# A change to a kernel

A Trainium2 kernel in raw Bass. Each change is traced through the code before it is run; then its result is given, and at the end why.

## The inputs

From the reference program:

~~~python
D_MODEL = 1024
BATCH = 1
SEQ = 512
DEPTH = 1
DEC_BATCH = 1
DEC_SEQ = 512
PAST_LEN = 128
N_META = 16
D_MIX = D_MODEL
RMS_EPS = 1e-6
DA_HEADS = 4
DA_WIDTH = D_MIX // 2
DA_V_DIM = DA_WIDTH // DA_HEADS
DA_QK_DIM = DA_V_DIM // 2
ROPE_DIM = DA_QK_DIM // 4
ROPE_THETA = 500000.0
Q_BLOCK = 128
ML_WIDTH = D_MIX - DA_WIDTH
ML_HEADS = 4
ML_HEAD_DIM = ML_WIDTH // ML_HEADS
CHUNK = 64
CONV_W = 3
NEG_BIG = -1e30
OFF_DA_Q = 0
OFF_DA_K = OFF_DA_Q + DA_WIDTH
OFF_DA_V = OFF_DA_K + DA_WIDTH
OFF_ML_QK = OFF_DA_V + DA_WIDTH
OFF_ML_V = OFF_ML_QK + 2 * ML_WIDTH
OFF_ML_O = OFF_ML_V + ML_WIDTH
OFF_GATES = OFF_ML_O + ML_WIDTH
N_GATES = 4 * ML_HEADS
D_IN = OFF_GATES + N_GATES
N_EXPERTS = 16
CAP_FACTOR = 2
D_FF_EXPERT = 2816
kernel_name = "hymba_diffattn_mlstm_ec_encoder"
_drawn_inputs = setup_inputs
def setup_inputs(seed: int = 0) -> dict:
    key = jax.random.key(seed)
    ks = jax.random.split(key, 24)
    nrm = lambda k, s: jax.random.normal(k, s, jnp.float32)
    bi = 0.1 * nrm(ks[5], (DEPTH, 2, ML_HEADS))
    bf = jnp.linspace(3.0, 6.0, ML_HEADS, dtype=jnp.float32)[None, None] + 0.1 * nrm(ks[6], (DEPTH, 2, ML_HEADS))
    b_gates = jnp.concatenate([bi[:, 0], bf[:, 0], bi[:, 1], bf[:, 1]], axis=-1)
    return {
        "x_prompt": nrm(ks[0], (BATCH, SEQ, D_MODEL)),
        "x_sample": nrm(ks[1], (DEC_BATCH, DEC_SEQ, D_MODEL)),
        "meta": nrm(ks[2], (N_META, D_MODEL)),
        "g_mix": 1.0 + 0.1 * nrm(ks[3], (DEPTH, D_MODEL)),
        "w_in": nrm(ks[4], (DEPTH, D_MODEL, D_IN)) * D_MODEL ** -0.5,
        "b_gates": b_gates,
        "conv_w": nrm(ks[7], (DEPTH, CONV_W, 2 * ML_WIDTH)) * CONV_W ** -0.5,
        "g_q": 1.0 + 0.1 * nrm(ks[8], (DEPTH, DA_QK_DIM)),
        "g_k": 1.0 + 0.1 * nrm(ks[9], (DEPTH, DA_QK_DIM)),
        "lam_q1": 0.1 * nrm(ks[10], (DEPTH, DA_QK_DIM)),
        "lam_k1": 0.1 * nrm(ks[11], (DEPTH, DA_QK_DIM)),
        "lam_q2": 0.1 * nrm(ks[12], (DEPTH, DA_QK_DIM)),
        "lam_k2": 0.1 * nrm(ks[13], (DEPTH, DA_QK_DIM)),
        "g_da_out": 1.0 + 0.1 * nrm(ks[14], (DEPTH, DA_V_DIM)),
        "g_ml_out": 1.0 + 0.1 * nrm(ks[15], (DEPTH, ML_HEAD_DIM)),
        "w_out": nrm(ks[16], (DEPTH, D_MIX, D_MODEL)) * D_MIX ** -0.5,
        "g_ffn": 1.0 + 0.1 * nrm(ks[17], (DEPTH, D_MODEL)),
        "w_router": nrm(ks[18], (DEPTH, D_MODEL, N_EXPERTS)) * D_MODEL ** -0.5,
        "w_gate": nrm(ks[19], (DEPTH, N_EXPERTS, D_MODEL, D_FF_EXPERT)) * D_MODEL ** -0.5,
        "w_up": nrm(ks[20], (DEPTH, N_EXPERTS, D_MODEL, D_FF_EXPERT)) * D_MODEL ** -0.5,
        "w_down": nrm(ks[21], (DEPTH, N_EXPERTS, D_FF_EXPERT, D_MODEL)) * D_FF_EXPERT ** -0.5,
    }
def setup_inputs(seed=0):
    import zlib
    import numpy as np
    out = dict(_drawn_inputs(seed))
    spreads = {}
    factors = {}
    for name, (base, spread) in spreads.items():
        noise = np.random.default_rng([zlib.crc32(name.encode()), seed]).standard_normal(out[name].shape)
        drawn = base * np.exp(spread * noise) if base else spread * noise
        out[name] = __import__('jax').numpy.asarray(drawn.astype(out[name].dtype))
    for name, factor in factors.items():
        out[name] = (out[name] * factor).astype(out[name].dtype)
    return out
~~~

## The kernel

This version passes the check below. Parts that the changes do not touch are left out, as marked.

~~~python
import math
from contextlib import ExitStack
import concourse.bass as bass
from concourse import mybir
from concourse.alu_op_type import AluOpType as ALU
F32 = mybir.dt.float32
F32R = mybir.dt.float32r
BF16 = mybir.dt.bfloat16
U32 = mybir.dt.uint32
ACT = mybir.ActivationFunctionType
AX = mybir.AxisListType
P = 128
N_META = 16
SEQ = 512
G = 2
# ... lines 16 to 20 left out
HEADS = 4
# ... lines 22 to 29 left out
N_EXP = 16
# ... lines 31 to 36 left out
NZ = len(ZROWS)
# ... lines 38 to 94 left out
def build(nc, x_meta, x_prompt, x_sample, g_mix, w_in, b_gates, conv_w, g_q, g_k, lams, g_da, g_ml,
          w_out, g_ffn, w_router, w_gate, w_up, w_down, rope_cos, rope_sin, out, xn_rows, zv_rows, stages=5):
    with ExitStack() as ctx:
# ... lines 98 to 125 left out
        h_whole, h_lo = h_map.both("h", [P, KD, TZ])
        w_map = Map(nc, base, A_V, A_QK)
        w_hi, w_whole, w_lo = zip(*[(w_map(f"w_hi{i}", [P, 2, 512], F32R), *w_map.both(f"w{i}", [P, 2, 512])) for i in range(NW)])
        fifth = Map(nc, base, A_V + NW * A_SLOT, A_QK)
        v_maps = [Map(nc, base, A_V, A_V + NW * A_SLOT)] * 4 + [fifth]
        v_hi, v_whole, v_lo = zip(*[(m(f"vw_hi{i}", [P, 2, VW[i]], F32R), *m.both(f"vw{i}", [P, 2, VW[i]]))
                                    for i, m in enumerate(v_maps)])
        mixT, mix_lo = Map(nc, base, A_HT, A_W).both("mixT", [P, KD, G * T])
        qk_map = Map(nc, base, A_Q, A_V)
        qT, q_lo = qk_map.both("qT", [P, HEADS, TZ])
        kT, k_lo = qk_map.both("kT", [P, HEADS, TZ])
        act_step, dve_step, pool_step = ((sem(f"{name}_step"), [0]) for name in ("act", "dve", "pool"))
        mv_loaded, mix_loaded = sem("mv_loaded"), sem("mix_loaded")
        pad_clear = sem("pad_clear")
        spr = [Map(nc, base, A_W + 8 * T * i, A_S)(f"spr{i}", [P, 2 * T]) for i in range(2)]
        spr_loaded = [sem(f"spr_loaded{i}") for i in range(2)]
        unit_rows = zv_rows[0].rearrange("r d -> (r d)")[0:16 * T].rearrange("(u n) -> u n", u=8)
        col_done, col_ready, rows_ready, rows_stored = (sem(n) for n in "col_done col_ready rows_ready rows_stored".split())
        def load_spr(sp, u):
            sp.dma_start(spr[u % 2][:], unit_rows[u:u + 1, :].to_broadcast([P, 2 * T])).then_inc(spr_loaded[u % 2], 16)
        mix_rows = xn_rows[0:P * HEADS * G * T // D, :].rearrange("r d -> (r d)").rearrange("(p h t) -> p h t", p=P, h=HEADS)
        MO = Map(nc, base, A_MO, A_MV)("MO", [P, NZ, HALF])
        MV = Map(nc, base, A_MV, A_QK)("MV", [P, NZ, HEADS, HD + 1])
        MQK = Map(nc, base, A_QK, A_END)("MQK", [P, 2 * HEADS, G, T])
        ps = ctx.enter_context(nc.psum_tensor("ps", [P, 8, 512], F32))
        psf = ps[:].rearrange("p b n -> p (b n)")
        def banks(a, rows=P):
            return psf[0:rows, 512 * a:]
        block = ctx.enter_context(nc.Block())
        zT_done, zp_ready, cy_ready, mqk_ready = (sem(s) for s in "zT_done zp_ready cy_ready mqk_ready".split())
        project(nc, locals())
        head_map = Map(nc, base, A_QK, A_END)
        wo_a, wo_a_lo = head_map.both("wo_a", [P, 2 * HEADS, G, T])
        wo_a_hi = Map(nc, base, A_QK, A_END)("wo_a_hi", [P, 2 * HEADS, G, T], F32R)
        row_bytes = D * 4
        pw1 = A_Q + NC5 * (T + P) * 4
        raw_at = {4: A_SPARE, 5: A_SPARE + row_bytes, 6: A_Q + 2 * row_bytes, 7: pw1}
        hi_at = {4: A_Q, 5: A_Q + row_bytes, 6: A_SPARE - 2 * 2 * T * 4, 7: pw1 + row_bytes}
        wo_raw, wo_low_t, wo_high_t = {}, {}, {}
        for k in range(KD):
            if k < HEADS:
                wo_high_t[k], wo_raw[k], wo_low_t[k] = (x[:, k::HEADS, half, 0:512] for x, half in ((wo_a_hi, 0), (wo_a, 1), (wo_a_lo, 1)))
            else:
                whole, low = Map(nc, base, raw_at[k], A_END).both(f"wo{k}", [P, 2, 512])
                wo_raw[k], wo_low_t[k] = whole[:], low[:]
                wo_high_t[k] = Map(nc, base, hi_at[k], A_END)(f"wo_hi{k}", [P, 2, 512], F32R)[:]
        wo_loaded = [sem(f"wo_loaded{k}") for k in range(KD - 1)]
        wo_loaded.insert(5, wo_loaded[4])
        wo_high, wo_low = sem("wo_high"), sem("wo_low")
        s_done, p_ready, ew_ready, n_done, n_read = (sem(f"m_{s}") for s in "s_done p_ready ew_ready n_done n_read".split())
        hT_read, r_ready, o_done, x2_ready = (sem(s) for s in "hmT_read r_ready o_done x2_ready".split())
        x2_stored = [sem(f"x2_stored{i}") for i in range(2)]
# ... lines 178 to 183 stand in the diff
            if k in (4, 5, 6):
                act.wait_ge(n_done, 35)
            if k == 6:
                act.wait_ge(ew_ready, 35)
# ... lines 188 to 197 stand in the diff
        o_rows = [2 * N_META if g is None else P for g, _ in o_chunks]
        o_col = [0 if g is None else mixcol(g, c) for g, c in o_chunks]
        def high_mix(act, i):
            at = slice(o_col[i], o_col[i] + o_rows[i])
            nc.scalar.activation(mix_hi[i % 2][:, :, 0:o_rows[i]], mixT[:, :, at], ACT.Copy).then_inc(mix_high, 1)
        def low_mix(pool, i):
            at = slice(o_col[i], o_col[i] + o_rows[i])
            pool.wait_ge(mix_high, i + 1)
            nc.gpsimd.tensor_tensor(mix_lo[:, :, at], mixT[:, :, at], mix_hi[i % 2][:, :, 0:o_rows[i]].bitcast(F32),
                                    ALU.subtract).then_inc(mix_low, 1)
        turn_hm = None
        if stages >= 3:
            turn_hm = mlstm(nc, locals())
        if stages >= 4:
            late = Map(nc, base, rows_at, A_Q)
            AFF = late("AFF", [P, NC5, G * N_EXP])
            loaded = [sem(f"piece_loaded{i}") for i in range(NR)]
            raw = weight_ring(nc, locals())
            project_out(nc, locals())
        if stages >= 5:
            experts(nc, locals())
def rms_rstd(nc, step, ss, rstd, n, eps):
    step(nc.scalar.activation(rstd, ss, ACT.Ln, bias=eps, scale=1.0 / n))
    return nc.scalar.activation(rstd, rstd, ACT.Exp, scale=-0.5)
def chained(eng, steps):
    sem, count = steps
    def step(ins):
        count[0] += 1
        ins.then_inc(sem, 1)
        eng.wait_ge(sem, count[0])
    return step
def project(nc, e):
    ident, causal, cos2, sin2, gq, gk, gda, gml, cols = (e[k] for k in "ident causal cos2 sin2 gq gk gda gml cols".split())
    lamv, lam, bgate, eps, gz, gates, rowt, colt, em = (e[k] for k in "lamv lam bgate eps gz gates rowt colt em".split())
    h_whole, h_hi, h_lo, w_whole, w_hi, w_lo = (e[k] for k in "h_whole h_hi h_lo w_whole w_hi w_lo".split())
    v_whole, v_hi, v_lo = (e[k] for k in "v_whole v_hi v_lo".split())
    qT, kT, q_lo, k_lo, MO, MV, MQK = (e[k] for k in "qT kT q_lo k_lo MO MV MQK".split())
    col_done, col_ready, rows_ready, rows_stored, unit_rows = (
        e[k] for k in "col_done col_ready rows_ready rows_stored unit_rows".split())
    zv_rows, mix_rows = e["zv_rows"], e["mix_rows"]
    banks, base, sem = e["banks"], e["base"], e["sem"]
    early = Map(nc, base, A_QK, A_END)
    xin = [early(f"xin{i}", [P, D]) for i in range(3)]
    xs = [early(f"xs{i}", [P, D]) for i in range(2)]
    sq = early("sq", [P, 512])
    qn = [early(f"qn{i}", [P, 512]) for i in range(3)]
    rt = early("rt", [P, 8, ROPE])
    rt2 = early("rt2", [P, 8, ROPE])
    ss = early("ss", [P, 2 * NZ])
    ss8 = early("ss8", [P, 2, 8])
    rowsin = early("rowsin", [32, P])
    heads = Map(nc, base, A_QK, A_END)
# ... lines 250 to 309 left out
    N = len(units)
    TILES = G * NC5
    STEPS = N + 8
# ... lines 313 to 315 left out
    for s in range(N):
# ... lines 317 to 332 left out
    def load_v(sp, v):
        if v < NV:
            sp.wait_ge(z_done, N_QK)
        else:
# ... lines 337 to 339 left out
            elif n < 4:
# ... lines 341 to 442 left out
    def _(pool):
# ... lines 444 to 454 left out
        def low_h(c):
            whole, hi, lo = (x[:, :, ZCOL[c]:ZCOL[c] + ZROWS[c]] for x in (h_whole, h_hi, h_lo))
            pool.wait_ge(h_high, c + 1)
            nc.gpsimd.tensor_tensor(lo, whole, hi.bitcast(F32), ALU.subtract).then_inc(h_low, 1)
        def low_w(u):
            pool.wait_ge(w_high, u + 1)
            w = u % NW
            nc.gpsimd.tensor_tensor(w_lo[w][:], w_whole[w][:], w_hi[w][:].bitcast(F32), ALU.subtract).then_inc(w_low, 1)
        def low_v(v):
            pool.wait_ge(v_high, v + 1)
            lo, whole, hi = (x[v % NV][:, :, 0:width(v // UB)] for x in (v_lo, v_whole, v_hi))
            nc.gpsimd.tensor_tensor(lo, whole, hi.bitcast(F32), ALU.subtract).then_inc(v_low, 1)
# ... lines 467 to 492 left out
        for h in range(HEADS):
            pool.wait_ge(k_high, h + 1)
            nc.gpsimd.tensor_tensor(k_lo[:, h], kT[:, h], k_hi[:, h].bitcast(F32), ALU.subtract).then_inc(k_low, 1)
# ... lines 496 to 514 left out
    def _(pe):
# ... lines 516 to 623 left out
        def turn_out(t):
            R = CROWS[t % NC5]
            pe.wait_ge(on_ready, t + 1)
            pe.wait_ge(aT_read, min(N, 4 * t + 9))
# ... lines 628 to 645 left out
        def turn_gates():
            pe.wait_ge(f_read, NZ)
            pe.wait_ge(s_exp, 2 * N)
# ... lines 649 to 663 left out
        for s in range(STEPS + 3):
            if s < N:
                scores(s)
            if 2 <= s <= N + 1:
                turn(s - 2)
            if s == N:
                turn_gates()
            if 3 <= s <= N + 2:
# ... lines 672 to 676 left out
        for x in range(1, 2 * HEADS + 1):
            if x == 1:
                pe.wait_ge(aT_read, N)
                pe.wait_ge(o_read, TILES)
                pe.wait_ge(f_read, N_F)
            elif x == 2:
# ... lines 683 to 691 left out
    def _(act):
# ... lines 693 to 815 left out
        for s in range(STEPS + 4):
# ... lines 817 to 825 left out
            if s < N:
                softmax(s)
            if 2 <= s <= N + 1:
# ... lines 829 to 877 left out
    def _(dve):
# ... lines 879 to 890 left out
        for u in range(UB):
            dve.wait_ge(w_high, u + 1)
            nc.vector.tensor_tensor(w_lo[u][:], w_whole[u][:], w_hi[u][:].bitcast(F32), ALU.subtract).then_inc(w_low_dve, 1)
# ... lines 894 to 932 left out
        for i in range(N_Z):
# ... lines 934 to 945 left out
            if i == N_QK:
                dve.wait_ge(lam_exp, 2)
                step(nc.vector.tensor_tensor(lam[:, 2:3], lam[:, 1:2], lam[:, 0:1], ALU.subtract))
                step(nc.vector.tensor_scalar(lam[:, 3:4], lam[:, 2:3], -LAM_INIT, None, ALU.add))
        def low_q(h):
            dve.wait_ge(q_high, h + 1)
            nc.vector.tensor_tensor(q_lo[:, h], qT[:, h], q_hi[:, h].bitcast(F32), ALU.subtract).then_inc(q_low, 1)
# ... lines 953 to 983 left out
        for s in range(STEPS):
            if s + 1 < HEADS:
                low_q(s + 1)
            if s < N:
# ... lines 988 to 994 left out
            if 1 <= s <= N:
# ... lines 996 to 1005 left out
        def gate_rows():
            dve.wait_ge(g_exp, 1)
            step(nc.vector.tensor_tensor(gb[:], gb[:], ga[:], ALU.subtract))
            yield
            step(nc.vector.memset(ga[:], 0.0))
            yield
            for d, order in ((0, slice(None)), (1, slice(None, None, -1))):
                step(nc.vector.tensor_tensor_scan(rowt[:, d, order], gb[:, d, order], ga[:, d, order], 0.0, ALU.add, ALU.add))
                yield
                step(nc.vector.tensor_tensor_scan(rowt[:, 4 + d, order], gb[:, d, order], li[:, d, order], 0.0, ALU.add, ALU.max))
                yield
            step(nc.vector.tensor_tensor(rowt[:, 2:4], li, rowt[:, 0:2], ALU.subtract))
            yield
            nc.vector.tensor_tensor(rowt[:, 0:2], rowt[:, 0:2], rowt[:, 4:6], ALU.subtract).then_inc(rows_ready, 1)
            yield
        gate_steps = gate_rows()
        dve.wait_ge(zT_done, 1)
        nc.vector.memset(zp[:, :, 0:1], 0.0)
        nc.vector.memset(zp[:, :, T + 1:T + 2], 0.0).then_inc(const_made, 1)
        gates_magnitude()
        for j in range(2 * HEADS):
            w = [cols[:, 8 * t + j:8 * t + j + 1] for t in range(3)]
            y = cy[j % 2]
            dve.wait_ge(zp_ready, j + 1)
            if j >= 2:
                dve.wait_ge(mqk_ready, j - 1)
            step(nc.vector.tensor_scalar(y[:], zp[:, :, 0:T], w[0], None, ALU.mult))
            step(nc.vector.scalar_tensor_tensor(y[:], zp[:, :, 1:T + 1], w[1], y[:], ALU.mult, ALU.add))
            nc.vector.scalar_tensor_tensor(y[:], zp[:, :, 2:T + 2], w[2], y[:], ALU.mult,
                                           ALU.add).then_inc(cy_ready, 1)
            if j < 4:
                next(gate_steps)
                next(gate_steps)
def mlstm(nc, e):
    ident, causal, gml, colt, em, eps = (e[k] for k in "ident causal gml colt em eps".split())
    mixT, MO, MV, MQK, spr, spr_loaded = (e[k] for k in "mixT MO MV MQK spr spr_loaded".split())
    banks, base, sem = e["banks"], e["base"], e["sem"]
    weights = Map(nc, base, A_Q, A_MO)
    pw = [weights(f"pw{i}", [P, NC5, T + P]) for i in range(2)]
    ew = [weights(f"ew{i}", [P, T + P]) for i in range(2)]
    dg = [weights(f"dg{i}", [P, 2 * T]) for i in range(2)]
    late = Map(nc, base, A_W + 2 * 8 * T, A_S)
    den = [late(f"den{i}", [P, 2]) for i in range(2)]
    sh = late("sh", [P, 2, HEADS])
    hsq = late("hsq", [P, HALF])
    hm = late("hm", [P, NC5, HALF])
    hn = [late(f"hn{i}", [P, HALF]) for i in range(2)]
    s_done, p_ready, ew_ready, n_done, n_read, hT_read = (e[k] for k in "s_done p_ready ew_ready n_done n_read hT_read".split())
    dg_ready = sem("m_dg_ready")
    den_ready, half_ready = (sem(f"m_{s}") for s in "den_ready half_ready".split())
    hsq_ready, sh_ready, hr_ready, hn_ready, hT_done = (
        sem(s) for s in "hsq_ready sh_ready hr_ready hn_ready hmT_done".split())
    act_step, dve_step, pool_step = (e[k] for k in "act_step dve_step pool_step".split())
    units = [(g, h) for g in range(G) for h in range(HEADS)]
# ... lines 1060 to 1067 stand in the diff
    def where(n):
        u, c = divmod(n, NC5)
        return u, c, CROWS[c], CCOL[c]
    def turn_out(pe, o):
        R = CROWS[o % NC5]
        pe.wait_ge(hn_ready, o + 1)
        if o >= 1:
            pe.wait_ge(hT_read, o)
        for h in range(HEADS):
            mm = pe.transpose(banks(7)[:, h * P:h * P + R], hn[o % 2][0:R, h * HD:(h + 1) * HD], ident[0:R, 0:R])
        mm.then_inc(hT_done, 1)
    block = e["block"]
    @block.sync
    def _(sp):
        for c in [*range(1, NZ), 0]:
            if c == 0:
                sp.wait_ge(e["pad_clear"], 4)
            src = e["zv_rows"][1, ZCOL[c]:ZCOL[c] + ZROWS[c], :].rearrange("p (h d) -> p h d", h=HEADS)
            sp.dma_start(MV[0:ZROWS[c], c, :, 0:HD], src).then_inc(e["mv_loaded"], 16)
        sp.dma_start(mixT[:, 0:HEADS], e["mix_rows"]).then_inc(e["mix_loaded"], 16)
        wo_rows = e["w_out"].rearrange("o (k p) (n c) -> (o p) k n c", p=P, n=2)
        def load_wo(k):
            sp.dma_start(e["wo_raw"][k], wo_rows[:, k]).then_inc(e["wo_loaded"][k], 16)
        load_wo(4)
        load_wo(5)
        for u in range(2, len(units)):
            sp.wait_ge(ew_ready, NC5 * (u - 1))
            e["load_spr"](sp, u)
            if u >= 6:
                sp.wait_ge(s_done, NC5 * (u - 1))
                load_wo(u - 6)
        sp.wait_ge(s_done, NC5 * 7)
        load_wo(2)
        sp.wait_ge(n_done, NC5 * 7)
        load_wo(6)
        sp.wait_ge(s_done, NC5 * 8)
        load_wo(3)
        sp.wait_ge(n_done, NC5 * 8)
        load_wo(7)
        sp.wait_ge(e["mix_loaded"], 16)
    @block.tensor
    def _(pe):
        def scores(n):
            u, c, R, t = where(n)
            g, h = units[u]
            if n < 2:
                pe.wait_ge(e["zp_ready"], 2 * HEADS - 1 + n)
            if c == 0 and g == 0:
                pe.wait_ge(e["mqk_ready"], HEADS + h + 1)
            if n >= 2:
                pe.wait_ge(p_ready, n - 1)
            for at, a, b in HALVES:
# ... lines 1120 to 1122 left out
        def sums(n):
# ... lines 1124 to 1129 left out
            if n >= 3:
                pe.wait_ge(n_read, n - 2)
            for d, over in ((0, range(0, c + 1)), (1, range(c, NC5))):
                for s in over:
                    at = t - CCOL[s] if d == 0 else T - CCOL[s] + t
                    mm = pe.matmul(banks(SUMS[n % 3])[:, d * (HD + 1):(d + 1) * (HD + 1)],
                                   pw[u % 2][:, s, at:at + P],
                                   MV[:, zc(g, s), h], start=(s == over[0]), stop=(s == over[-1]))
            mm.then_inc(n_done, 1)
        for s in range(N + NC5):
            if s < N:
                scores(s)
            if 0 <= s - NC5 < N:
                sums(s - NC5)
            if s - 11 in outs:
                turn_out(pe, outs.index(s - 11))
    @block.gpsimd
    def _(pool):
        def mask(u):
            pool.wait_ge(spr_loaded[u % 2], 16 * (u // 2 + 1))
            if u >= 2:
                pool.wait_ge(ew_ready, NC5 * (u - 1))
            for d in range(2):
                nc.gpsimd.tensor_tensor(dg[u % 2][0:N_META, T * d:T * d + N_META], spr[u % 2][0:N_META, T * d:T * d + N_META],
                                        causal[0:N_META, d, 0:N_META], ALU.add)
                to, src = (x[u % 2][:, T * d + N_META:T * (d + 1)].rearrange("p (c n) -> p c n", n=P) for x in (dg, spr))
                ins = nc.gpsimd.tensor_tensor(to, src, causal[:, d].unsqueeze(1).to_broadcast([P, NC5 - 1, P]), ALU.add)
            ins.then_inc(dg_ready, 1)
        def norm_out(o):
            g, c = divmod(o, NC5)
            R = CROWS[c]
            pool.wait_ge(hr_ready, o + 1)
            if o >= 2:
                pool.wait_ge(hT_done, o - 1)
            y = hn[o % 2][0:R, :]
            y4 = y.rearrange("p (h d) -> p h d", h=HEADS)
            x4 = hm[0:R, c].rearrange("p (h d) -> p h d", h=HEADS)
            nc.gpsimd.tensor_tensor(y4, x4, sh[0:R, o % 2].unsqueeze(2).to_broadcast([R, HEADS, HD]),
                                    ALU.mult).then_inc(hg_ready, 1)
        def weigh_gates(c):
            y = MO[0:ZROWS[c], c].rearrange("p (h d) -> p h d", h=HEADS)
            nc.gpsimd.tensor_tensor(y, y, gml[0:ZROWS[c], :].unsqueeze(1).to_broadcast([ZROWS[c], HEADS, HD]), ALU.mult)
        mask(0)
        mask(1)
        pool.wait_ge(e["col_ready"], 1)
        for s in range(LAST):
            u, c = divmod(s, NC5)
            if c == 0 and 1 <= u and u + 1 < len(units):
                mask(u + 1)
            if 0 <= s - 1 < NZ:
                weigh_gates(s - 1)
            if s - 9 in outs:
# ... lines 1182 to 1187 stand in the diff
        act.preload_act_table_set(EXP_LN)
        act.wait_ge(e["col_ready"], 1)
        def weigh(n):
            u, c, R, t = where(n)
            a, w = spr[u % 2], ew[n % 2]
            act.wait_ge(spr_loaded[u % 2], 16 * (u // 2 + 1))
            if n >= 2:
                act.wait_ge(p_ready, n - 1)
            if c < NC5 - 1:
                nc.scalar.activation(w[0:R, R:T - t], a[0:R, t + R:T], ACT.Exp, bias=colt[0:R, 0, c, u:u + 1])
            if c > 0:
                nc.scalar.activation(w[0:R, T - t:T], a[0:R, T:T + t], ACT.Exp, bias=colt[0:R, 1, c, u:u + 1])
            act.wait_ge(dg_ready, u + 1)
            for d in range(2):
                ins = nc.scalar.activation(w[0:R, T * d:T * d + R], dg[u % 2][0:R, T * d + t:T * d + t + R], ACT.Exp,
                                           bias=colt[0:R, d, c, u:u + 1])
            ins.then_inc(ew_ready, 1)
        def halve(n):
            u, c, R, t = where(n)
            h = units[u][1]
            act.wait_ge(den_ready, n + 1)
            if u == HEADS:
                act.wait_ge(hg_ready, c + 1)
            nc.scalar.activation(hm[0:R, c, h * HD:(h + 1) * HD], banks(SUMS[n % 3], R)[:, 0:HD], ACT.Copy,
                                 scale=den[n % 2][0:R, 0:1]).then_inc(half_ready, 1)
        def square_out(o):
            R, c = CROWS[o % NC5], o % NC5
            act.wait_ge(n_read, outs[o] + 1)
            if o >= 1:
                act.wait_ge(sh_ready, o)
            nc.scalar.activation(hsq[0:R, :], hm[0:R, c], ACT.Square).then_inc(hsq_ready, 1)
        def rstd_out(o):
            R = CROWS[o % NC5]
            act.wait_ge(sh_ready, o + 1)
            rms_rstd(nc, step, sh[0:R, o % 2], sh[0:R, o % 2], HD, eps[0:R, :]).then_inc(hr_ready, 1)
        def store_out(o):
            R, a = CROWS[o % NC5], mixcol(*divmod(o, NC5))
            act.wait_ge(hT_done, o + 1)
            src = banks(7)[:, 0:HALF].rearrange("p (h t) -> p h t", h=HEADS)[:, :, 0:R]
            nc.scalar.activation(mixT[:, HEADS:, a:a + R], src, ACT.Copy).then_inc(hT_read, 1)
        weigh(0)
        for s in range(LAST):
            if s + 1 < N:
                weigh(s + 1)
            if 0 <= s - 7 < N:
                halve(s - 7)
            if s - 8 in outs:
                square_out(outs.index(s - 8))
            if s - 9 in outs:
# ... lines 1237 to 1244 stand in the diff
                e["high_mix"](act, 0)
    @block.vector
    def _(dve):
        step = chained(dve, dve_step)
        dve.wait_ge(e["cy_ready"], 2 * HEADS)
        for x in pw:
            step(nc.vector.memset(x[:, 0], 0.0))
        dve.wait_ge(e["col_ready"], 1)
        def apply(n):
            u, c, R, t = where(n)
            dve.wait_ge(s_done, n + 1)
            dve.wait_ge(ew_ready, n + 1)
            if u >= 2:
                dve.wait_ge(n_done, NC5 * (u - 1))
            for to, a, b in ((0, t, T), (T - t, 0, t + R)):
                ins = nc.vector.scalar_tensor_tensor(pw[u % 2][0:R, c, to:to + b - a], banks(SCORES[n % 2], R)[:, PH + a:PH + b],
                                                     HD ** -0.5, ew[n % 2][0:R, to:to + b - a], ALU.mult, ALU.mult)
            ins.then_inc(p_ready, 1)
        def divisors(n):
            u, c, R, t = where(n)
            s = banks(SUMS[n % 3], R)[:, 0:2 * (HD + 1)].rearrange("p (d w) -> p d w", d=2)[:, :, HD]
            d = den[n % 2][0:R, :]
            dve.wait_ge(n_done, n + 1)
            if n >= 2:
                dve.wait_ge(n_read, n - 1)
            step(nc.vector.scalar_tensor_tensor(d, s, -1.0, em[0:R, :, c, u], ALU.mult, ALU.max))
            step(nc.vector.tensor_tensor(d, d, s, ALU.max))
            nc.vector.reciprocal(d, d).then_inc(den_ready, 1)
        def add_half(n):
            u, c, R, t = where(n)
            h = units[u][1]
            out = hm[0:R, c, h * HD:(h + 1) * HD]
            dve.wait_ge(half_ready, n + 1)
            nc.vector.scalar_tensor_tensor(out, banks(SUMS[n % 3], R)[:, HD + 1:2 * HD + 1], den[n % 2][0:R, 1:2], out, ALU.mult,
                                           ALU.add).then_inc(n_read, 1)
        def sum_out(o):
            R = CROWS[o % NC5]
            dve.wait_ge(hsq_ready, o + 1)
            if o >= 2:
                dve.wait_ge(hg_ready, o - 1)
            nc.vector.tensor_reduce(sh[0:R, o % 2], hsq[0:R, :].rearrange("p (h d) -> p h d", h=HEADS), AX.X,
                                    ALU.add).then_inc(sh_ready, 1)
        def gate_out(o):
            g, c = divmod(o, NC5)
            R = CROWS[c]
            dve.wait_ge(hg_ready, o + 1)
            y = hn[o % 2][0:R, :]
            nc.vector.tensor_tensor(y, y, MO[0:R, zc(g, c)], ALU.mult).then_inc(hn_ready, 1)
        for s in range(LAST):
            if s < N:
                apply(s)
            if 0 <= s - 6 < N:
                divisors(s - 6)
            if 0 <= s - 7 < N:
                add_half(s - 7)
            if s - 8 in outs:
# ... lines 1301 to 1308 stand in the diff
UNITS_UP = 22
DOWN_PARTS = ((0, 4), (4, 4), (8, 4), (12, 4), (16, 3), (19, 3))
UNITS = UNITS_UP + 2 * len(DOWN_PARTS)
PIECES = 17
FULL = 5
def piece_of(u):
    if u < UNITS_UP:
        t, kind = divmod(u, 2)
        return 2 * (t // 2) + kind if t < 2 * FULL else 2 * FULL
    dg, d = divmod(u - UNITS_UP, len(DOWN_PARTS))
    return 2 * FULL + 1 + 3 * dg + d // 2
LAST_UNIT = [max(u for u in range(UNITS) if piece_of(u) == p) for p in range(PIECES)]
LOADS = [2 if p == 2 * FULL else 1 for p in range(PIECES)]
def piece_count(q):
    return 16 * sum(LOADS[i % PIECES] for i in range(q % NR, q + 1, NR))
def weight_ring(nc, e):
    ring = Map(nc, e["base"], A_Q, A_END)
    slots = [ring(f"raw{i}", [P, 2 * KD * 256]) for i in range(NR)]
    return slots[-1:] + slots[:-1]
def load_piece(eng, e, raw, loaded, q):
    ex, p = divmod(q, PIECES)
    slot, done = raw[q % NR], loaded[q % NR]
    if p < 2 * FULL:
        j, kind = divmod(p, 2)
        w = e[("w_gate", "w_up")[kind]]
        src = w[0, ex, :, 512 * j:512 * (j + 1)].rearrange("(k p) f -> p k f", p=P)
        eng.dma_start(slot[:].rearrange("p (k f) -> p k f", k=KD), src).then_inc(done, 16)
    elif p == 2 * FULL:
        both = slot[:].rearrange("p (i k f) -> p i k f", i=2, k=KD)
        for i, w in enumerate((e["w_gate"], e["w_up"])):
            src = w[0, ex, :, 512 * FULL:FF].rearrange("(k p) f -> p k f", p=P)
            eng.dma_start(both[:, i], src).then_inc(done, 16)
    else:
        dg, i = divmod(p - 2 * FULL - 1, 3)
        n = min(8, FF // P - 8 * i)
        src = e["w_down"][0, ex, 8 * P * i:8 * P * i + P * n, 512 * dg:512 * (dg + 1)].rearrange("(c p) d -> p c d", p=P)
        eng.dma_start(slot[:].rearrange("p (c d) -> p c d", d=512)[:, 0:n], src).then_inc(done, 16)
def unit_raw(raw, ex, u):
    slot = raw[(PIECES * ex + piece_of(u)) % NR]
    if u < UNITS_UP:
        t, kind = divmod(u, 2)
        if t < 2 * FULL:
            return slot[:].rearrange("p (k f) -> p k f", k=KD)[:, :, 256 * (t % 2):256 * (t % 2 + 1)]
        return slot[:].rearrange("p (i k f) -> p i k f", i=2, k=KD)[:, kind]
    d = (u - UNITS_UP) % len(DOWN_PARTS)
    c, n = DOWN_PARTS[d]
    c -= 8 * (d // 2)
    return slot[:].rearrange("p (c d) -> p c d", d=512)[:, c:c + n]
def project_out(nc, e):
    ident, eps, mixT, mix_lo, late = (e[k] for k in "ident eps mixT mix_lo late".split())
    banks, base, sem, raw, loaded = e["banks"], e["base"], e["sem"], e["raw"], e["loaded"]
    AFF = e["AFF"]
# ... lines 1361 to 1366 left out
    wo_low_t, wo_high_t, wo_low, n_done, n_read, hT_read = (
        e[k] for k in "wo_low_t wo_high_t wo_low n_done n_read hT_read".split())
    mix_hi, mix_high, mix_low, p_ready = (e[k] for k in "mix_hi mix_high mix_low p_ready".split())
# ... lines 1370 to 1375 left out
    ex = parts("ex", [P, 2, 2, N_EXP])
    mx = parts("mx", [P, 2, 2, 4])
    chunks, rows, col = e["o_chunks"], e["o_rows"], e["o_col"]
    META = chunks.index((None, 0))
    OUT_BANKS = (4, 0)
    def dram_rows(i):
        if i == META:
            return [(slice(N_META * g, N_META * (g + 1)), slice(T * g, T * g + N_META)) for g in range(G)]
        g, c = chunks[i]
        return [(slice(0, P), slice(T * g + CCOL[c], T * g + CCOL[c] + P))]
    def x_rows(i):
        if i == META:
            return [(slice(N_META * g, N_META * (g + 1)), e["x_meta"]) for g in range(G)]
        g, c = chunks[i]
        return [(slice(0, P), e[("x_prompt", "x_sample")[g]][0, P * (c - 1):P * c, :])]
    x_loaded = [sem(f"xr_loaded{i}") for i in range(2)]
    gffn_loaded, wr_loaded = sem("gffn_loaded"), sem("wr_loaded")
    o_done, x2_ready, x2_stored, xn_stored, r_ready = (e[k] for k in "o_done x2_ready x2_stored xn_stored r_ready".split())
    xs_ready, xn_ready = sem("xsc_ready"), sem("xn_ready")
    rT_done, rT_read = sem("rT_done"), sem("rT_read")
    t_done, t_read, r_done, r_max, r_exp = (sem(s) for s in "xnT_done xnT_read r_done r_max r_exp".split())
    N_OUT, N_SUMS = G * NC5, G * HEADS * NC5
    act_step, dve_step = e["act_step"], e["dve_step"]
    def loads(i):
        return 16 * (i // 2 + 1 + (1 if i % 2 == 0 and i >= META else 0))
    block = e["block"]
    @block.sync
    def _(sp):
        sp.wait_ge(e["ew_ready"], N_SUMS)
        sp.wait_ge(n_done, N_SUMS)
        for i in range(2):
            for r, src in x_rows(i):
                sp.dma_start(x[i][r, :], src).then_inc(x_loaded[i], 16)
        sp.wait_ge(e["hT_read"], N_OUT)
        sp.dma_start(gffn[:], e["g_ffn"].to_broadcast([P, D])).then_inc(gffn_loaded, 16)
        sp.dma_start(wr[:], e["w_router"].rearrange("o (k p) n -> (o p) k n", p=P)).then_inc(wr_loaded, 16)
        load_piece(sp, e, raw, loaded, 0)
        for i in range(NZ):
            sp.wait_ge(x2_ready, i + 1)
            for r, d in dram_rows(i):
                sp.dma_start(e["out"][d, :], x2[i % 2][r, :]).then_inc(x2_stored[i % 2], 16)
            if i + 2 < NZ:
                for r, src in x_rows(i + 2):
                    sp.dma_start(x[i % 2][r, :], src).then_inc(x_loaded[i % 2], 16)
            sp.wait_ge(xn_ready, i + 1)
            for r, d in dram_rows(i):
                sp.dma_start(e["xn_rows"][d, :], xn[i % 2][r, :]).then_inc(xn_stored[i % 2], 16)
        for q in range(1, NR):
            load_piece(sp, e, raw, loaded, q)
        for i in range(2):
            last = NZ - 1 - (NZ - 1 - i) % 2
            sp.wait_ge(x2_stored[i], loads(last))
# ... lines 1428 to 1436 stand in the diff
            R = rows[i]
            if i >= 2:
# ... lines 1439 to 1448 stand in the diff
                        mm = pe.matmul(banks(OUT_BANKS[i % 2] + n, R)[:, 0:512], m, w[k][:, n], start=(j == 0 and i3 == 0),
                                       stop=(j == KD - 1 and i3 == 2))
                if (i, j) in TURN_HM:
                    e["turn_hm"](pe, TURN_HM[i, j])
            mm.then_inc(o_done, 1)
        def turn(i):
            R = rows[i]
            pe.wait_ge(xn_ready, i + 1)
            if i >= 1:
                pe.wait_ge(t_read, i)
            else:
                pe.wait_ge(n_read, N_SUMS)
            for k in range(KD):
                mm = pe.transpose(banks(2)[:, k * P:k * P + R], xn[i % 2][0:R, k * P:(k + 1) * P], ident[0:R, 0:R])
            mm.then_inc(t_done, 1)
        def route(i):
            pe.wait_ge(t_read, i + 1)
            if i == 0:
                pe.wait_ge(wr_loaded, 16)
            else:
                pe.wait_ge(rT_read, i)
            for k in range(KD):
                mm = pe.matmul(banks(6, N_EXP)[:, 0:rows[i]], wr[:, k], xnT[i % 2][:, k, 0:rows[i]],
                               start=(k == 0), stop=(k == KD - 1))
            mm.then_inc(rT_done, 1)
        def turn_logits(i):
            pe.wait_ge(rT_read, i + 1)
            if i == 0:
                pe.wait_ge(hT_read, N_OUT)
            if i >= 1:
                pe.wait_ge(r_exp, i)
            for g, a, R in ([(0, 0, N_META), (1, N_META, N_META)] if i == META else [(0, 0, P)]):
                mm = pe.transpose(banks(7, R)[:, N_EXP * g:N_EXP * (g + 1)], logits[i % 2][:, a:a + R],
                                  ident[0:N_EXP, 0:N_EXP])
            mm.then_inc(r_done, 1)
        for s in range(NZ + 3):
            if s < NZ:
                product(s)
            if 0 <= s - 1 < NZ:
                turn(s - 1)
            if 0 <= s - 2 < NZ:
                route(s - 2)
            if 0 <= s - 3 < NZ:
                turn_logits(s - 3)
    @block.scalar
    def _(act):
        step = chained(act, act_step)
        def scale(i):
            R = rows[i]
            act.wait_ge(x2_ready, i + 1)
            s = sx[0:R, i % 2]
            step(nc.scalar.activation(junk[0:R, :], x2[i % 2][0:R, :], ACT.Square, accum_out=s[:, 0:1]))
            step(rms_rstd(nc, step, s[:, 0:1], s[:, 1:2], D, eps[0:R, :]))
            if i >= 2:
                act.wait_ge(t_done, i - 1)
                act.wait_ge(xn_stored[i % 2], loads(i - 2))
            nc.scalar.activation(xn[i % 2][0:R, :], x2[i % 2][0:R, :], ACT.Copy, scale=s[:, 1:2]).then_inc(xs_ready, 1)
        def exp(i):
            R, n = (N_META, 2) if i == META else (P, 1)
            act.wait_ge(r_max, i + 1)
            for g in range(n):
                ins = nc.scalar.activation(ex[0:R, i % 2, g], banks(7, R)[:, N_EXP * g:N_EXP * (g + 1)], ACT.Exp,
                                           bias=mx[0:R, i % 2, g, 0:1], accum_out=mx[0:R, i % 2, g, 1:2])
            ins.then_inc(r_exp, 1)
        def high_mix(i):
            if i >= 2:
# ... lines 1515 to 1522 stand in the diff
            if s < NZ:
                scale(s)
            if 0 <= s - 3 < NZ:
                exp(s - 3)
    @block.vector
    def _(dve):
        step = chained(dve, dve_step)
        def add(i):
            R = rows[i]
            dve.wait_ge(o_done, i + 1)
            dve.wait_ge(x_loaded[i % 2], loads(i))
            if i >= 2:
                dve.wait_ge(xs_ready, i - 1)
                dve.wait_ge(x2_stored[i % 2], loads(i - 2))
            nc.vector.tensor_tensor(x2[i % 2][0:R, :], banks(OUT_BANKS[i % 2], R)[:, 0:D], x[i % 2][0:R, :],
                                    ALU.add).then_inc(x2_ready, 1)
        def weight(i):
            R = rows[i]
            dve.wait_ge(xs_ready, i + 1)
            if i == 0:
                dve.wait_ge(gffn_loaded, 16)
            nc.vector.tensor_tensor(xn[i % 2][0:R, :], xn[i % 2][0:R, :], gffn[0:R, :], ALU.mult).then_inc(xn_ready, 1)
        def read_turned(i):
            R = rows[i]
            dve.wait_ge(t_done, i + 1)
            if i >= 2:
                dve.wait_ge(rT_done, i - 1)
            src = banks(2)[:, 0:D].rearrange("p (k t) -> p k t", k=KD)[:, :, 0:R]
            nc.vector.tensor_copy(xnT[i % 2][:, :, 0:R], src).then_inc(t_read, 1)
        def read_logits(i):
            dve.wait_ge(rT_done, i + 1)
            if i >= 2:
                dve.wait_ge(r_done, i - 1)
            nc.vector.tensor_copy(logits[i % 2][:, 0:rows[i]], banks(6, N_EXP)[:, 0:rows[i]]).then_inc(rT_read, 1)
        def maxima(i):
            R, n = (N_META, 2) if i == META else (P, 1)
            dve.wait_ge(r_done, i + 1)
            for g in range(n):
                ins = nc.vector.tensor_reduce(mx[0:R, i % 2, g, 0:1], banks(7, R)[:, N_EXP * g:N_EXP * (g + 1)], AX.X,
                                              ALU.max, negate=True)
            ins.then_inc(r_max, 1)
        def softmax(i):
            R, n = (N_META, 2) if i == META else (P, 1)
            dve.wait_ge(r_exp, i + 1)
            for g in range(n):
                m = mx[0:R, i % 2, g]
                to, slot = (g, 0) if i == META else chunks[i]
                step(nc.vector.reciprocal(m[:, 2:3], m[:, 1:2]))
                ins = nc.vector.tensor_scalar(AFF[0:R, slot, N_EXP * to:N_EXP * (to + 1)], ex[0:R, i % 2, g], m[:, 2:3], None,
                                              ALU.mult)
            ins.then_inc(r_ready, 1)
# ... lines 1574 to 1585 left out
def experts(nc, e):
# ... lines 1587 to 1590 left out
    RANKS = (CAP + 7) // 8 * 8
# ... lines 1592 to 1609 left out
    after = Map(nc, base, A_Q + NR * 2 * KD * 256 * 4, A_END)
# ... lines 1611 to 1623 left out
    index = ranking("index", [G * N_EXP, RANKS], U32)
# ... lines 1625 to 1692 left out
    def _(pe):
# ... lines 1694 to 1714 left out
        def up(ex, u):
# ... lines 1716 to 1721 left out
            elif ex >= 1:
# ... lines 1723 to 1861 left out
    def _(dve):
        step = chained(dve, e["dve_step"])
        def split_low(n):
            ex, u = divmod(n, UNITS)
            dve.wait_ge(hi_ready, n + 1)
            nc.vector.tensor_tensor(shaped(wlo[n % R_SPLIT], u), unit_raw(raw, ex, u),
                                    shaped(whi[n % R_SPLIT], u).bitcast(F32), ALU.subtract).then_inc(lo_ready, 1)
        dve.wait_ge(aT_done, 1)
        step(nc.vector.tensor_copy(work[0][:], banks(0, G * N_EXP)[:, PT:PT + T]))
        for r in range(RANKS // 8):
# ... lines 1872 to 1875 left out
            step(nc.vector.max_index(index[:, at], vals[:, at], a[:]))
        nc.vector.tensor_copy(indexf[:], index[:]).then_inc(ranked, 1)
# ... lines 1878 to 1896 left out
        def split_hid(ex, t):
            dve.wait_ge(hh_ready, PAIRS * ex + t + 1)
            at = slice(2 * t, 2 * t + 2)
            nc.vector.tensor_tensor(hx[:, at, C2:2 * C2], hid[t % 2][:], hx[:, at, 0:C2].bitcast(F32),
                                    ALU.subtract).then_inc(hl_ready, 1)
        def split_rows(ex):
# ... lines 1903 to 1906 left out
            nc.vector.tensor_tensor(xx[:, 0:6, C2:2 * C2].rearrange("p (b k) n -> p b k n", b=2), two,
                                    xx[:, 0:6, 0:C2].bitcast(F32).rearrange("p (b k) n -> p b k n", b=2), ALU.subtract)
            nc.vector.tensor_tensor(xx[:, 6:8, C2:2 * C2], one, xx[:, 6:8, 0:C2].bitcast(F32),
                                    ALU.subtract).then_inc(xl_ready, 1)
# ... lines 1911 to 1962 left out
~~~

## The check

Each version is built for the chip and then run in the instruction-level simulator with its race detector on. The run must end, and the outputs must be finite and agree with the reference within bounds. A version can fail by a data race, a semaphore race, a deadlock, NaN or inf, wrong values, a read of memory that it has not written, or a refusal by the build. The simulator fills memory that was never written with NaN and refuses most reads of bytes that still belong to an earlier tile.

## Change 1, to the kernel above

~~~diff
--- before.py
+++ after.py
@@ -178,6 +178,8 @@
         xn_stored = [sem(f"xn_stored{i}") for i in range(2)]
         stores = [16 * 6, 16 * 4]
         WO_ORDER = [0, 1, 2, 4, 5, 3, 6, 7]
+        POOL_ROWS = (4, 5)
+        DVE_ROWS = [k for k in WO_ORDER if k not in POOL_ROWS]
         def high_wo(act, i):
             k = WO_ORDER[i]
             act.wait_ge(wo_loaded[k], 32 if k in (4, 5) else 16)
@@ -188,10 +190,14 @@
             if k == 7:
                 act.wait_ge(n_done, 40)
             nc.scalar.activation(wo_high_t[k], wo_raw[k], ACT.Copy).then_inc(wo_high, 1)
-        def low_wo(dve, i):
-            k = WO_ORDER[i]
-            dve.wait_ge(wo_high, i + 1)
+        def low_wo(dve, k):
+            dve.wait_ge(wo_high, WO_ORDER.index(k) + 1)
             nc.vector.tensor_tensor(wo_low_t[k], wo_raw[k], wo_high_t[k].bitcast(F32), ALU.subtract).then_inc(wo_low, 1)
+        def low_wo_pool(pool, k):
+            pool.wait_ge(wo_high, WO_ORDER.index(k) + 1)
+            nc.gpsimd.tensor_tensor(wo_low_t[k], wo_raw[k], wo_high_t[k].bitcast(F32), ALU.subtract).then_inc(mix_low, 1)
+        def mix_lows(i):
+            return i + 1 + (len(POOL_ROWS) if i >= 1 else 0)
         mix_high, mix_low = sem("mix_high"), sem("mix_low")
         mix_hi = [Map(nc, base, at, A_END)(f"mix_hi{i}", [P, KD, P], F32R) for i, at in enumerate((A_B0, A_B1))]
         o_chunks = [(0, 1), (0, 2), (None, 0), (1, 1), (1, 2), (0, 3), (1, 3), (0, 4), (1, 4)]
@@ -1060,8 +1066,10 @@
     N = NC5 * len(units)
     outs = [n for n in range(N) if units[n // NC5][1] == HEADS - 1]
     LAST = N + 13
-    WO_STEPS = (31, 36, 40, 41, 42, 43, 44, 47)
-    MIX_STEP = 38
+    HIGH_STEPS = (31, 36, 39, 40, 41, 43, 44, 48)
+    LOW_STEPS = {31: 0, 36: 1, 40: 2, 48: 3, 49: 6, 50: 7}
+    POOL_STEPS = {40: 4, 41: 5}
+    MIX_STEP, MIX_HIGH_1, MIX_LOW_1 = 38, 47, 46
     SUMS = (2, 3, 6)
     SCORES = (4, 0)
     hg_ready = sem("hg_ready")
@@ -1182,6 +1190,10 @@
                 norm_out(outs.index(s - 9))
             if s == MIX_STEP:
                 e["low_mix"](pool, 0)
+            if s in POOL_STEPS:
+                e["low_wo_pool"](pool, POOL_STEPS[s])
+            if s == MIX_LOW_1:
+                e["low_mix"](pool, 1)
     @block.scalar
     def _(act):
         step = chained(act, act_step)
@@ -1237,8 +1249,11 @@
                 rstd_out(outs.index(s - 9))
             if s - 12 in outs:
                 store_out(outs.index(s - 12))
-            if s in WO_STEPS:
-                e["high_wo"](act, WO_STEPS.index(s))
+            if s == MIX_HIGH_1:
+                act.wait_ge(n_done, N)
+                e["high_mix"](act, 1)
+            if s in HIGH_STEPS:
+                e["high_wo"](act, HIGH_STEPS.index(s))
             if s == MIX_STEP:
                 act.wait_ge(hT_read, 2)
                 act.wait_ge(e["mix_loaded"], 16)
@@ -1301,8 +1316,8 @@
                 sum_out(outs.index(s - 8))
             if s - 10 in outs:
                 gate_out(outs.index(s - 10))
-            if s in WO_STEPS:
-                e["low_wo"](dve, WO_STEPS.index(s))
+            if s in LOW_STEPS:
+                e["low_wo"](dve, LOW_STEPS[s])
     return turn_out
 NR = 5
 R_SPLIT = 5
@@ -1428,9 +1443,9 @@
             sp.wait_ge(xn_stored[i], loads(last))
     @block.gpsimd
     def _(pool):
-        for i in range(1, NZ):
+        for i in range(2, NZ):
             e["low_mix"](pool, i)
-    TURN_HM = {(0, 1): 5, (0, 3): 6, (0, 5): 7, (0, 6): 8, (0, 7): 9}
+    TURN_HM = {(0, 3): 5, (0, 5): 6, (0, 7): 7, (1, 1): 8, (1, 3): 9}
     @block.tensor
     def _(pe):
         def product(i):
@@ -1439,10 +1454,12 @@
                 pe.wait_ge(x2_ready, i - 1)
             else:
                 pe.wait_ge(p_ready, N_SUMS - 1 + i)
-            pe.wait_ge(mix_low, i + 1)
+            pe.wait_ge(mix_low, e["mix_lows"](i))
             for j, k in enumerate(e["WO_ORDER"]):
-                if i == 0:
-                    pe.wait_ge(wo_low, j + 1)
+                if i == 0 and k in e["POOL_ROWS"]:
+                    pe.wait_ge(mix_low, 2 + e["POOL_ROWS"].index(k))
+                elif i == 0:
+                    pe.wait_ge(wo_low, e["DVE_ROWS"].index(k) + 1)
                 hi, lo = mix_hi[i % 2][:, k, 0:R], mix_lo[:, k, col[i]:col[i] + R]
                 for i3, (m, w) in enumerate(((hi, wo_high_t), (hi, wo_low_t), (lo, wo_high_t))):
                     for n in range(2):
@@ -1515,8 +1532,6 @@
                 act.wait_ge(o_done, i - 1)
             e["high_mix"](act, i)
         act.wait_ge(hT_read, N_OUT)
-        act.wait_ge(n_done, N_SUMS)
-        high_mix(1)
         for s in range(NZ + 4):
             if s + 2 < NZ:
                 high_mix(s + 2)
~~~

### Trace

1. The diff, hunk by hunk.
   - Rows 4 and 5 of `WO_ORDER` become `POOL_ROWS`; `DVE_ROWS` is [0, 1, 2, 3, 6, 7].
   - `low_wo` takes k. New `low_wo_pool` runs on GpSimd and increments `mix_low`. `mix_lows(i)` gives 1 for i = 0, otherwise i + 3.
   - `HIGH_STEPS`, `LOW_STEPS` and `POOL_STEPS` replace `WO_STEPS`; mix chunk 1 gets steps 47 (high) and 46 (low).
   - The GpSimd loop adds `low_wo_pool` and `low_mix(pool, 1)`.
   - The scalar loop adds `high_mix(act, 1)` behind `n_done` and moves the `high_wo` steps.
   - The vector loop uses `LOW_STEPS`.
   - In `project_out`, GpSimd starts at chunk 2, and `TURN_HM` becomes {(0,3):5, (0,5):6, (0,7):7, (1,1):8, (1,3):9}.
   - `product` waits on `mix_low` or `wo_low` by row.
   - The scalar block loses its `n_done` wait and `high_mix(1)`.

2. Constants. There are five chunks per group and eight units, so `N` = 40 and `LAST` = 53. `outs` is [15..19, 35..39], so outputs o = 5..9 belong to n = 35..39. All keys of the new step tables lie below 53, so none is skipped.

3. Does `mix_low` count correctly with two uses? Only GpSimd increments it. The order is `low_mix` 0 at step 38, row 4 at 40, row 5 at 41, chunk 1 at 46, then chunks 2 onward: counts 1, 2, 3, 4, 5. `product` waits for 1, then 2 and 3 for rows 4 and 5 (`2 + e["POOL_ROWS"].index(k)`), and 4 for i = 1. Every count matches. GpSimd's queue is strict FIFO by the Trainium skill's PSUM page, so the stream of increments has one order.

4. Does `wo_low` count correctly? DVE runs k = 0 at step 31, 1 at 36, 2 at 40, 3 at 48, 6 at 49 and 7 at 50, giving counts 1 to 6. The waits are `DVE_ROWS.index(k) + 1`, thus 1, 2, 3, 4, 5, 6. These agree. The dates matter, though: the fourth count now comes at step 48.

5. High halves. Rows 0, 1, 2, 4, 5, 3, 6, 7 go at steps 31, 36, 39, 40, 41, 43, 44, 48. `low_wo` waits `WO_ORDER.index(k) + 1`, so row 3 needs 6 (step 43) and row 7 needs 8 (step 48). Row 2 at step 39 needs `load_wo(2)`, which needs `s_done` 35, and PE reaches that with `scores(34)`. No backward wait appears here.

6. Is `low_wo_pool` legal on GpSimd? Its operands are `wo_low_t`, `wo_raw` and `wo_high_t`, all made with `Map` from SBUF addresses. GpSimd may not touch PSUM, and none of these is PSUM. It waits for `wo_high`, whose activation read `wo_raw` and wrote `wo_high_t`. This closes.

7. Does `high_mix(act, 1)` at step 47 read finished data? Chunk 1 is (0, 2), that is o = 2, stored by `store_out(2)` on ACT at step 29. The earlier `act.wait_ge(hT_read, 2)` does not cover the third store. PE's `turn_out(4)` at its step 30 waits `hT_read` ≥ 4, and PE only later issues the sums that bring `n_done` to 40. The new `act.wait_ge(n_done, N)` therefore implies it. The DMA half is covered by `mix_loaded` at step 38. What lies at `A_B1` is in lines left out; the `n_done` wait was carried along, the `hT_read` 10 wait was not.

8. Do the moved transposes still meet their waiters? `TURN_HM` is tested inside the j loop, after row j's matmuls. For i = 0, j = 3 is row 4, j = 5 is row 3 and j = 7 is row 7. Thus `turn_out(5)` now follows row 4, and `turn_out(6)` follows row 3.
   `turn_out(5)`: PE needs `wo_low` 1, 2, 3 (DVE step 40) and `mix_low` 2 (GpSimd step 40). Before those steps no wait needs `hT_done` beyond 5, so it runs and `hT_done` becomes 6.

9. `turn_out(6)`: PE first passes row 5 with `mix_low` 3 (GpSimd step 41), then at j = 5 executes `pe.wait_ge(wo_low, e["DVE_ROWS"].index(k) + 1)` with k = 3, which is `wo_low` ≥ 4. That increment is `low_wo(3)` on DVE at step 48.
   What stands before it on DVE at step 48? The loop body orders `gate_out` before `if s in LOW_STEPS`. At s = 48, s - 10 = 38 and `outs.index(38)` = 8, so `gate_out(8)` comes first with `dve.wait_ge(hg_ready, o + 1)`, that is 9.

10. Who gives `hg_ready` 9? Only `norm_out` increments it, so the ninth is `norm_out(8)`, at GpSimd step 47 (47 - 9 = 38). It does `pool.wait_ge(hT_done, o - 1)`, that is 7. `hT_done` gains one per `turn_out`: 0 to 4 in the mLSTM loop make 5, `turn_out(5)` makes 6, and `turn_out(6)` makes 7.
    The chain is DVE `gate_out(8)` → GpSimd `norm_out(8)` → PE `turn_out(6)` → PE's wait for `wo_low` 4 → DVE `low_wo(3)`, queued behind `gate_out(8)`. It closes on itself.

11. Can anything break the loop? PE could reach `turn_out(6)` earlier only if its wait were already met, but counts 1 to 3 are all that DVE has issued before step 48. PE waits in order, since `turn_out(6)` is issued after the row 3 matmuls. No other printed instruction increments `wo_low`, `hg_ready` or `hT_done`, and left-out lines could not reorder the printed DVE body.
    In the passing version row 3's low half was at DVE step 43 and `turn_out(6)` followed j = 3, so `hT_done` 7 needed only DVE step 41. The change moved both ends: the low half later, the transpose later.

12. Do the engines reach that point, or does something stop earlier? GpSimd step 46 runs `norm_out(7)`, which needs `hT_done` 6 and has it, then `low_mix(pool, 1)`, which needs ACT's step 47. ACT at step 47 runs `square_out(9)` (`sh_ready` 9 from `sum_out(8)`, DVE step 46), `rstd_out(8)` and `store_out(5)` (`hT_done` 6), then `high_mix(act, 1)`. All are met. DVE step 47 needs `hg_ready` 8 from `norm_out(7)`, also met. GpSimd then stops in `norm_out(8)`, DVE in `gate_out(8)`, PE at `wo_low` 4, and ACT at step 48 in `store_out(6)` for `hT_done` 7.

13. Weighing. The counts on `mix_low` and `wo_low` are consistent, the GpSimd operands are legal, and the early chunk 1 read is ordered through PE. The cycle of step 10 rests on semaphore counts and queue order alone, so it holds on every schedule. The unseen layout at `A_B1` is only a possible fault. The forecast is a deadlock among DVE, GpSimd and PE around step 48.

Verdict before the run: it deadlocks (chance of passing: 3 in 100).

### Result

The version deadlocked.

~~~text
DeadlockException: Deadlock detected!
simulate(): machine quiescent with 24 timeline(s) still parked — deadlock:
  core 0 I-6773: parked on SemWait { wait: SyncWait { sync_type: semaphore, id: 213, ant_name: Some("hmT_done"), wait_mode: sem_ge_imm, wait_value: Some(7), wait_reg: None }, receive_overhead_ns: 35 }
  core 0 I-7233: parked on SemWait { wait: SyncWait { sync_type: semaphore, id: 213, ant_name: Some("hmT_done"), wait_mode: sem_ge_imm, wait_value: Some(7), wait_reg: None }, receive_overhead_ns: 8 }
  core 0 I-7850: parked on SemWait { wait: SyncWait { sync_type: semaphore, id: 214, ant_name: Some("hg_ready"), wait_mode: sem_ge_imm, wait_value: Some(9), wait_reg: None }, receive_overhead_ns: 7 }
  core 0 I-7888: parked on SemWait { wait: SyncWait { sync_type: semaphore, id: 196, ant_name: Some("hmT_read"), wait_mode: sem_ge_imm, wait_value: Some(10), wait_reg: None }, receive_overhead_ns: 0 }
  core 0 I-8007: parked on SemWait { wait: SyncWait { sync_type: semaphore, id: 190, ant_name: Some("wo_low"), wait_mode: sem_ge_imm, wait_value: Some(4), wait_reg: None }, receive_overhead_ns: 29 }
[cut]
~~~

## Trying a fix

Steps 9 and 10 found it: hmT_done 7, hg_ready 9 and wo_low 4 are the parked waits. `(0, 7): 7` repeats the slip: `gate_out(9)` precedes `low_wo(6)`. `turn_out(6)` must precede row 3 and `turn_out(7)` row 6; moving them keeps the new low-half schedule.

~~~diff
--- before.py
+++ after.py
@@ -1446,5 +1446,5 @@
         for i in range(2, NZ):
             e["low_mix"](pool, i)
-    TURN_HM = {(0, 3): 5, (0, 5): 6, (0, 7): 7, (1, 1): 8, (1, 3): 9}
+    TURN_HM = {(0, 3): 5, (0, 4): 6, (0, 5): 7, (1, 1): 8, (1, 3): 9}
     @block.tensor
     def _(pe):
~~~

After row 5, `turn_out(6)` needs `hn_ready` 7 (DVE step 46) and `hT_read` 6 (ACT step 47), neither needing row 3. After row 3, `turn_out(7)` needs `hn_ready` 8 and `hT_read` 7, available before DVE step 49. Outputs 8 and 9 need nothing from later PE rows. Counts and bytes stay the same. The remaining risk is the hidden layout at `A_B1`, now used before all outputs finish; a pass is still likely. Chance of passing: 84 in 100.

The patched version passed the check.

The run confirms the new transpose order ends without deadlock or race and with values in bounds; it was not run on a chip. The patch cures the fault and adds no wait. It keeps every step table and gives up only part of the spacing in `TURN_HM`: `turn_out(6)` has one row fewer before it, `turn_out(7)` two. Earlier entries in `LOW_STEPS` would be another place. Moving `turn_out(7)` was not tested alone. The forecast's risk at `A_B1` guessed at left-out lines.

## Why change 1 failed

The deciding rule comes from the code's semaphore counts and in-order engine streams: a transpose may not stand behind a PE wait whose increment is queued behind something that needs that transpose.

Before the change, `turn_out(6)` followed j = 3 and `turn_out(7)` j = 5, whose low halves came at DVE steps 41 and 43, ahead of `gate_out(8)` and `gate_out(9)`. A chip has the same waits and would hang too (not run).

The trace in hindsight. The forecast was right. Step 10 decided it, with the queue order from step 9, and step 12 named four of the five parked waits that the message prints; the fifth, `hmT_read` 10 (I-7888), follows from them.

Step 11 is false where it says "`hT_done` 7 needed only DVE step 41": `turn_out(6)` also waits for `hn_ready` 7, which `gate_out(6)` gives at DVE step 46. Step 41 is only the date of the last low half required. Step 8 leaves out the same kind of wait: `turn_out(5)` also needs `hn_ready` 6, from `gate_out(5)` at DVE step 45. `norm_out(5)` asks for `hT_done` 4 and `store_out(4)`, earlier in ACT's stream, for 5. The chain needs no more than the five transposes of the mLSTM loop, so the conclusion of step 8 stands.

The trace stopped at the first cycle and did not see the second, through `turn_out(7)`. The doubt in step 7 about `A_B1` rested on left-out lines. The failing run does not settle it, but the patched version writes chunk 1 there at the same step 47, behind the same `n_done` wait, and passed.

To carry over. When an increment is moved to a later step of one engine and work is moved behind the matching wait on another, check that no earlier instruction in the first engine's stream needs, directly or through other engines, what stands behind that wait. Repeat this for each transpose moved, since clearing one cycle can expose the next.
